# A change to a kernel

A Trainium2 kernel in raw Bass. Each change is traced through the code before it is run; then its result is given, and at the end why.

## The inputs

From the reference program:

~~~python
D_MODEL = 1024
BATCH = 1
SEQ = 512
DEPTH = 2
DEC_BATCH = 8
DEC_SEQ = 1
PAST_LEN = 256
PAGE_SIZE = 128
HEAD_DIM = 64
N_SB_HEADS = 3 * D_MODEL // (4 * HEAD_DIM)
SB_WIDTH = N_SB_HEADS * HEAD_DIM
N_CONV_CH = SB_WIDTH
N_MEM_HEADS = 4
MEM_WIDTH = N_MEM_HEADS * HEAD_DIM
MIX_WIDTH = SB_WIDTH + MEM_WIDTH
N_MEM = 256
CONV_WIDTH = 31
D_FF = 2816
N_EXPERTS = 8
TOP_K = 2
D_FF_EXPERT = 1408
Q_BLOCK = 128
SB_BIAS_INIT = -6.0
N_A_LAYERS = DEPTH // 2
N_B_LAYERS = DEPTH - N_A_LAYERS
N_DENSE = (DEPTH + 1) // 2
N_MOE = DEPTH // 2
EPS = 1e-6
kernel_name = 'yoco_conformer_stickbreaking_decoder_step'
~~~

The reference program's inputs, by name, type and shape:

~~~text
x_prompt: float32 [1, 512, 1024]
x_sample: float32 [8, 1, 1024]
mem_prompt: float32 [1, 256, 1024]
cache_k: float32 [20, 128, 12, 64]
cache_v: float32 [20, 128, 12, 64]
page_table: int32 [8, 2]
cache_mem_k: float32 [2, 8, 256, 4, 64]
cache_mem_v: float32 [2, 8, 256, 4, 64]
state_conv: float32 [1, 8, 30, 768]
w_in_a: float32 [1, 1024, 1792]
conv_w: float32 [1, 31, 768]
conv_b: float32 [1, 768]
conv_ln_g: float32 [1, 768]
conv_ln_b: float32 [1, 768]
w_out_a: float32 [1, 1024, 1024]
w_q_b: float32 [1, 1024, 1024]
w_out_b: float32 [1, 1024, 1024]
sb_bias: float32 [1, 12]
g_kv: float32 [1024]
w_kv: float32 [1024, 1536]
g_mem: float32 [2, 1024]
w_mem_kv: float32 [2, 1024, 512]
g_pre_mix: float32 [2, 1024]
g_post_mix: float32 [2, 1024]
g_pre_ffn: float32 [2, 1024]
g_post_ffn: float32 [2, 1024]
w_gate_d: float32 [1, 1024, 2816]
w_up_d: float32 [1, 1024, 2816]
w_down_d: float32 [1, 2816, 1024]
w_router: float32 [1, 1024, 8]
b_router: float32 [1, 8]
w_gate_e: float32 [1, 8, 1024, 1408]
w_up_e: float32 [1, 8, 1024, 1408]
w_down_e: float32 [1, 8, 1408, 1024]
~~~

## The kernel

This version passes the check below. Parts that the changes do not touch are left out, as marked.

~~~python
import itertools
from contextlib import ExitStack
import concourse.bass as bass
from concourse import mybir
F32 = mybir.dt.float32
F32R = mybir.dt.float32r
I32 = mybir.dt.int32
ACT = mybir.ActivationFunctionType
ALU = mybir.AluOpType
AX = mybir.AxisListType.X
P = 128
D = 1024
KD = D // P
TP = 512
# ... lines 15 to 49 left out
FN = 2
FP = FS - FN
PH = 4
TQ = T // PH
LEAD = 8
WIN = TP // PH + LEAD
NW = LEAD + 1
SUB = P // PH
NG = FP * PH
WSLOTS = 4
# ... lines 60 to 62 left out
def build(nc, a, o):
    (y_prompt, y_sample, conv_prompt, k_prompt, v_prompt, mem_k_prompt, mem_v_prompt,
     conv_sample, k_sample, v_sample) = o
    with ExitStack() as ctx:
# ... lines 67 to 81 left out
        A = 99072
# ... lines 83 to 96 left out
        cP = at("cP", [P, 2, TP], F32, A + 18432)
# ... lines 98 to 101 left out
        wring = at("wring", [P, WSLOTS, NW * P], F32, A + 48704)
        lnsq = at("lnsq", [P, FS, T], F32, A + 48704)
        ushift = at("ushift", [P, FP, PH, WIN], F32, A + 67136)
        ubn = at("ubn", [P, FN, PAST + T], F32, A + 75840)
        ubp = at("ubp", [P, 2, PH, LEAD + TQ], F32, A + 80256)
        utl = at("utl", [P, FP, 10 * PH], F32, A + 84672)
        utail = at("utail", [P, FS * P], F32, A + 85312)
        crow4 = at("crow4", [NW * PH, NG * P], F32, A + 79360)
        wcol = at("wcol", [P, NG, NW * PH], F32, A + 88384)
# ... lines 111 to 187 left out
        before = small("before", [P, P])
# ... lines 189 to 223 left out
        ps = ctx.enter_context(nc.psum_tensor("ps", [P, 8, 512], F32))
# ... lines 225 to 238 left out
        sq_ready, sq_used, root_ready, rstd_ready = map(sem, "sq_ready sq_used root_ready rstd_ready".split())
# ... lines 240 to 244 left out
        us_in, cb_in, wb_dve, wb_pool, cg, ce, ln_acc = map(sem, "us_in cb_in wb_dve wb_pool cg ce ln_acc".split())
# ... lines 246 to 257 left out
        sd_step, mb_step = map(sem, "sd_step mb_step".split())
        MEM_SS, MEM_ROOT, MEM_INV, MEM_SC = 2, 3, 4, 6
        SD_ZB, SD_ZC, SD_E, SD_L, SD_SP, SD_C, SD_X, SD_W = 1, 2, 3, 4, 5, 6, 7, 9
        MB_Z, MB_MAX, MB_E, MB_INV, MB_P, MB_T, MB_PT, MB_O, MB_OWN, MB_S = range(B + 1, B + 11)
        MB_ALL, MIX_ALL = B + 10, 3
        sb_z, sb_zc, sb_e, sb_l, sb_s, sb_hi, sb_lo, sb_c, sb_w, sb_pv = map(
            sem, "sb_z sb_zc sb_e sb_l sb_s sb_hi sb_lo sb_c sb_w sb_pv".split())
        wr_ready, lg_done, lgT, rt_root, ht_ready, rr, rr_exp, rr_m1, mask_ready, cnt_done, slots_ready, jobs_ready, io_ready = map(
            sem, "wr_ready lg_done lgT rt_root ht_ready rr rr_exp rr_m1 mask_ready cnt_done slots_ready jobs_ready io_ready".split())
        gf_in = sem("gf_in")
        rows_zero, xs_in, g0_in, gt_in = map(sem, "rows_zero xs_in g0_in gt_in".split())
        ew_in = [sem(f"ew_in{i}") for i in range(6)]
        ew_hi, ew_lo, ew_used, eg_done, eg_silu, ea_tmp, ea_hi, ea_lo = map(
            sem, "ew_hi ew_lo ew_used eg_done eg_silu ea_tmp ea_hi ea_lo".split())
        ed_done, ey_low, ey_ready, er_done, ej_hi, ys_out, ys_ready = map(
            sem, "ed_done ey_low ey_ready er_done ej_hi ys_out ys_ready".split())
        eb_free = [sem(f"eb_free{i}") for i in range(4)]
        yr_in = [sem(f"yr_in{i}") for i in range(NT + 1)]
        gp_in, f_1, f_2, f_root, f_n, f_y = map(
            sem, "gp_in f_1 f_2 f_root f_n f_y".split())
        y_out = sem("y_out")
        block = ctx.enter_context(nc.Block())
        def halves(ap):
            return ap.rearrange("p (h n) -> p h n", h=2)
        def pair(q):
            return ps[:, 2 * q:2 * q + 2, 0:HALF]
        def planes(ap):
            return ap.rearrange("p (g t) -> p g t", g=PH)
        def phased(ap):
            return ap.rearrange("p (t g) -> p g t", g=PH)
        def phased_halves(ap):
            return ap.rearrange("p (t h g) -> p h g t", h=2, g=PH // 2)
        def plane_pair(q):
# ... lines 291 to 296 stand in the diff
            return (wb_dve, WSLOTS + (n - WSLOTS) // 2 + 1) if n % 2 == 0 else (wb_pool, (n - WSLOTS) // 2 + 1)
        def window_weights(n):
            return (wring[:, n % WSLOTS, :].rearrange("p (a c) -> p a c", c=SUB),
                    wcol[:, n, :].unsqueeze(2).to_broadcast([P, NW * PH, SUB]),
                    id32[:, :].unsqueeze(1).to_broadcast([P, NW * PH, SUB]))
        def heads(ap):
            return ap.rearrange("m h d -> m (h d)")
        def row_broadcast(src, shape_ap):
            return bass.AP(tensor=src.tensor, offset=src.offset, ap=[[0, P]] + shape_ap)
        def copied_out(e, f):
            e.wait_ge(tp_free[f % 2], f // 2 + 1)
        def gain(off, k):
            return gT[:, off + k:off + k + 1]
        win, wgd, wud = a["w_in_a"][0], a["w_gate_d"][0], a["w_up_d"][0]
        xs_t = xs.rearrange("(b c) d -> b c d", c=C)
        ys_t = ys.rearrange("(b c) d -> b c d", c=C)
        DN_CUTS = [2, 2, 2, 2, 1, 1, 1]
        DN_K0 = [sum(DN_CUTS[:i]) for i in range(len(DN_CUTS))]
        seg_w = {i: TP - P * i for i in range(NT)}
        PER_JOB = KE + len(DN_CUTS)
        RAW, SPLIT = 6, 3
        assert PER_JOB % RAW == 0 and PER_JOB % SPLIT == 0 and sum(DN_CUTS) == KE
        EB = [0, 1, 6, 7]
        EB_USES = [7, 7, 6, 6]
        def eb_at(n):
            return n % 4, n // 4
        SEG_AT = {0: 0, 1: 512, 3: 896, 2: 1024}
        tap_last = {}
        PG_AT = [0, 1, 4, 7, 2, 3, 5, 6]
        KV_ROWS = [3, 3, 3, 3, 2, 2, 2, 2]
        def kv_group(m):
            return range(sum(KV_ROWS[:m]), sum(KV_ROWS[:m + 1]))
        def kv_fill(n):
# ... lines 330 to 336 left out
        def _(e):
# ... lines 338 to 373 left out
            for s in range(PH):
                e.dma_start(crow4[5 - s:5 - s + CW, :].rearrange("k (q s c) -> k q s c", s=PH, c=SUB)[:, :, s, :], tapw)\
                    .then_inc(us_in, 16)
# ... lines 377 to 396 left out
            def shift(k):
                e.wait_ge(tile_free[1], M_IN // 2 + FN + k + 1)
                e.wait_ge(us_in, 16 * PH + 256 * k)
                for q in range(PH):
                    for s in range(PH):
                        e.dma_start(ushift[SUB * s:SUB * s + SUB, k, q, :], ubp[SUB * q:SUB * q + SUB, k % 2, s, 0:WIN])\
                            .then_inc(us_in, 16)
            def unshift(k):
                e.wait_ge(ce, k + 1)
                if k:
                    e.wait_ge(cb_in, 256 * k)
                for q in range(PH):
                    for b in range(PH):
                        g = PH - 1 - b
                        e.dma_start(cT[SUB * q:SUB * q + SUB, FN + k, g * TQ:g * TQ + TP // PH],
                                    cP[SUB * b:SUB * b + SUB, k % 2, q * P:(q + 1) * P]).then_inc(cb_in, 16)
# ... lines 413 to 582 left out
        def _(e):
# ... lines 584 to 610 left out
                e.tensor_tensor(out=wlo[:, s, :], in0=raw[:, s, :], in1=whi[:, s, :].bitcast(F32), op=ALU.subtract).then_inc(w_lo, 1)
            def lo_of_at(c, i, n):
                s = c % 2
                e.wait_ge(w_hi, i * n + (c + 1))
                e.tensor_tensor(out=wlo[:, s, :], in0=raw[:, s, :], in1=whi[:, s, :].bitcast(F32), op=ALU.subtract).then_inc(w_lo, 1)
            def lo_tiles(t0, ks):
                for n, k in enumerate(ks):
                    t = t0 + n
                    e.wait_ge(hi_ready, t + 1)
                    e.tensor_tensor(out=hl[:, k, :], in0=tmp[:, t % NTMP, :],
                                           in1=hh[:, k, :].bitcast(F32), op=ALU.subtract)\
                     .then_inc(tmp_used, 1)
            lo_of(0)
            for k in range(KD):
                t = T_N0 + k
                e.wait_ge(hi_ready, t + 1)
                e.tensor_tensor(out=planes(hl[:, k, :]), in0=phased(tmp[:, t % NTMP, :]),
                                in1=planes(hh[:, k, :].bitcast(F32)), op=ALU.subtract).then_inc(tmp_used, 1)
            for g in range(U_MEM, U_IN):
                lo_of(g + 1)
            e.wait_ge(mkv_out, 64)
            e.memset(ubn[:, :, 0:PAST], 0.0).then_inc(u_zero, 1)
            e.memset(ubp[:, :, :, 0:LEAD], 0.0).then_inc(u_zero, 1)
            with e.Fori(0, 3) as i:
                for j in range(2):
                    lo_of_at(U_IN + j + 1, i, 2)
            lo_of(U_OUTA)
            e.wait_ge(tile_done, M_IN)
            e.memset(memA.pdp[:, :, :], 0.0).then_inc(wp_zero, 1)
            e.wait_ge(sel_ready, 5)
            copied_out(e, TP_W)
            copied_out(e, TP_W + 1)
            for n in range(WSLOTS + 1, NG, 2):
# ... lines 644 to 650 stand in the diff
            for g in range(U_OUTA + 1, U_GU):
                lo_of(g + 1)
            def lo_hidden(i, j):
                e.wait_ge(ga_hi, i * 2 + (j + 1))
                e.tensor_tensor(out=actl[:, bass.ds(i * 2 + j, 1), :], in0=tmp[:, 2 + j:3 + j, :],
                                       in1=acth[:, bass.ds(i * 2 + j, 1), :].bitcast(F32), op=ALU.subtract).then_inc(ga_lo, 1)
            with e.Fori(0, KF // 2) as i:
                for j in range(2):
                    lo_of_at(U_GU + j + 1, i, 2)
                    lo_hidden(i, j)
            with e.Fori(0, 2) as i:
                for j in range(6):
                    lo_of_at(U_DN + j + 1, i, 6)
            with e.Fori(0, 3) as i:
                for j in range(2):
                    lo_of_at(U_KV + j + 1, i, 2)
            for g in range(U_Q, U_OUTB - 1):
                lo_of(g + 1)
            copied_out(e, TP_KV + 18)
            copied_out(e, TP_KV + 19)
            e.dma_start(v_prompt[0].rearrange("(i p) h d -> p i (h d)", p=P), vtok[:, :, :]).then_inc(kv_out, 16)
            e.dma_start(k_prompt[0].rearrange("(i p) h d -> p i (h d)", p=P), ktok[:, :, :]).then_inc(kv_out, 16)
            e.dma_start(v_sample.rearrange("b s h d -> b (s h d)"), kvdec[0:B, 0, :]).then_inc(kv_out, 16)
            e.dma_start(k_sample.rearrange("b s h d -> b (s h d)"), kvdec[0:B, 1, :]).then_inc(kv_out, 16)
            e.wait_ge(qd_out, 32)
            e.memset(wpad[0][:, :], 0.0).then_inc(wp_zero, 1)
            e.memset(wpad[1][:, :], 0.0).then_inc(wp_zero, 1)
            e.wait_ge(sb_c, NH)
            e.memset(memB.pdp[:, :, :], 0.0).then_inc(wp_zero, 1)
            for g in range(U_OUTB - 1, U_END - 1):
                lo_of(g + 1)
            e.wait_ge(tile_done, M_END)
            e.iota(ioe[:, :, :], pattern=[[0, NT + 1], [1, E]], base=-E, channel_multiplier=0).then_inc(io_ready, 1)
# ... lines 684 to 724 left out
        def _(e):
            def hi_of(g):
# ... lines 727 to 730 left out
                e.activation(whi[:, s, :], raw[:, s, :], ACT.Copy).then_inc(w_hi, 1)
            def hi_of_at(c, i, n):
# ... lines 733 to 735 left out
                e.activation(whi[:, s, :], raw[:, s, :], ACT.Copy).then_inc(w_hi, 1)
            def hi_tile(t, k):
                e.wait_ge(tmp_ready, t + 1)
                e.activation(hh[:, k, :], tmp[:, t % NTMP, :], ACT.Copy).then_inc(hi_ready, 1)
# ... lines 740 to 745 left out
            def root(n):
                e.wait_ge(sq_used, SUM_END[n])
                e.activation(halves(rstd[:, :]), ps[:, 4:6, 0:HALF], ACT.Sqrt, scale=1.0 / D, bias=eps[:, :])\
                 .then_inc(root_ready, 1)
# ... lines 750 to 753 left out
                             accum_out=ms[:, i:i + 1]).then_inc(mem_step, 1)
            e.wait_ge(mem_step, MEM_SS)
            e.activation(ms[:, 2:4], ms[:, 0:2], ACT.Sqrt, scale=1.0 / D, bias=eps[:, :]).then_inc(mem_step, 1)
            copied_out(e, TP_X + KD - 1)
            copied_out(e, TP_X + KD)
            for k in range(KD):
                square(S_X0 + k, x[:, k, :])
            root(0)
            for layer in range(2):
                for k in range(KD):
                    copied_out(e, TP_MEM + k // 2)
                    e.activation(hmh[:, layer, k, :], mT[:, k, :], ACT.Copy, scale=gain(G_MEM + 8 * layer, k))\
                     .then_inc(hm_hi, 1)
            hi_of(0)
            for k in range(KD):
                t = T_N0 + k
                e.wait_ge(tmp_ready, t + 1)
                e.activation(planes(hh[:, k, :]), phased(tmp[:, t % NTMP, :]), ACT.Copy).then_inc(hi_ready, 1)
            for g in range(U_MEM, U_IN):
                hi_of(g + 1)
            with e.Fori(0, 3) as i:
                for j in range(2):
                    hi_of_at(U_IN + j + 1, i, 2)
                    e.wait_ge(tile_free[1], i * 2 + (M_IN // 2 + j - 1))
                    e.wait_ge(tile_done, i * 4 + (M_IN + 2 * j + 1))
                    e.activation(halves(tmp[:, j, :]), pair(0), ACT.Sigmoid).then_inc(tile_free[0], 1)
            hi_of(U_OUTA)
            for t in range(FM):
                e.wait_ge(tile_done, M_QM + t + 1)
                e.activation(phased_halves(qmA[:, t, :]), plane_pair(t), ACT.Copy, scale=HD ** -0.5).then_inc(tile_free[t], 1)
            def conv_evict(k):
                e.wait_ge(cg, PH * (k + 1))
                if k == 0:
# ... lines 787 to 793 stand in the diff
                e.activation(planes(hh[:, k, :])[:, :, 0:TP // PH], phased(src), ACT.Copy).then_inc(mix_hi, 1)
            def weights(m, g):
                e.wait_ge(mp_max, g + 1)
                for i in range(NT):
                    e.activation(m.p[:, g % 2, i, :], ps[:, i // 2, (i % 2) * NMEM:(i % 2 + 1) * NMEM],
                                 ACT.Exp, bias=stm[:, g % 2, i:i + 1], accum_out=sts[:, g % 2, i:i + 1]).then_inc(mp_e, 1)
            def turned(m, g):
                e.wait_ge(mp_t, g + 1)
                e.wait_ge(mp_o, g)
                e.activation(m.pT[:, 0, :], ps[:, 4, :], ACT.Copy).then_inc(mp_pT, 1)
            def decode_weights(m, q, done):
# ... lines 805 to 810 stand in the diff
                e.activation(utail[0:PAST + B, lo * P:hi * P], ps[0:PAST + B, 6 + f % 2, 0:(hi - lo) * P], ACT.Copy)\
                 .then_inc(tp_free[f % 2], 1)
            e.wait_ge(tp_done, TP_MA + 1)
            e.activation(memA.kT[:, :, :].rearrange("p f n -> p (f n)"), ps[:, 4, :], ACT.Copy).then_inc(tp_free[TP_MA % 2], 1)
            e.wait_ge(tp_done, TP_MA + 2)
            e.activation(qrowA[0:B, :], ps[0:B, 5, 0:NMEM], ACT.Copy).then_inc(tp_free[(TP_MA + 1) % 2], 1)
# ... lines 817 to 830 stand in the diff
            turned(memA, 3)
            e.wait_ge(mp_o, 2)
            mix_high_planes(FS, ps[:, 6, :])
            for k in range(FS):
                e.wait_ge(ln_xc, k + 1)
                e.activation(planes(lnsq[:, k, :]), conv_out(k), ACT.Square).then_inc(ln_sq, 1)
            e.wait_ge(mp_o, 4)
            mix_high_planes(FS + 1, ps[:, 7, :])
            e.wait_ge(ln_sum, 2)
            e.activation(halves(rstd[:, :]), ps[:, 0:2, 0:HALF], ACT.Sqrt, scale=1.0 / (FS * P), bias=eps[:, :])\
             .then_inc(ln_root, 1)
            e.wait_ge(mb_step, MB_S)
            for c in range(FM):
                ins = e.activation(planes(hh[:, FS + c, :])[:, :, TP // PH:TQ],
                                   ps[:, 3, 64 + c * B:64 + c * B + B].rearrange("p (t g) -> p g t", g=PH), ACT.Copy)
            ins.then_inc(mix_hi, 1)
            e.preload_act_table(ACT.Silu)
            for k in range(FS):
                t = T_MIXA + k
                e.wait_ge(ln_y, k + 1)
                e.wait_ge(tmp_used, t - NTMP + 1)
                e.activation(planes(tmp[:, t % NTMP, :]), conv_out(k), ACT.Silu, scale=gT[:, G_LNG + k:G_LNG + k + 1],
                             bias=gT[:, G_LNB + k:G_LNB + k + 1]).then_inc(tmp_ready, 1)
                hi_tile(t, k)
            def y_squares(q0, tile0, y, ks):
                for k in ks:
                    e.wait_ge(tile_free[k % 2], (tile0 + k) // 2 + 1)
                    square(q0 + 2 + k, y[:, k, :])
            def x_hi(off, k):
                e.activation(hh[:, k, :], x[:, k, :], ACT.Copy, scale=gain(off, k)).then_inc(n_hi, 1)
            def x_squares(q0, x0, off=None):
                for k in range(KD):
# ... lines 863 to 879 left out
            def hidden(i, j):
# ... lines 881 to 883 left out
                e.activation(acth[:, bass.ds(i * 2 + j, 1), :], tmp[:, 2 + j:3 + j, :], ACT.Copy).then_inc(ga_hi, 1)
# ... lines 885 to 900 left out
            with e.Fori(0, 2) as i:
                e.dma_start(ysz[:, bass.ds(i * YFILL, YFILL), :],
                            zero[:, 0:256].unsqueeze(1).to_broadcast([P, YFILL, 256])).then_inc(rows_zero, 16)
                for j in range(6):
# ... lines 905 to 910 left out
                    e.activation(whi[:, c % 2, :], raw[:, c % 2, :], ACT.Copy).then_inc(w_hi, 1)
# ... lines 912 to 932 left out
            for m in range(KD):
                if m % 2 == 0 and m < KD - 2:
                    hi_of(U_Q + m // 2 + 1)
                for n in kv_group(m):
                    if n % 2 == 0:
                        f, dst, src = kv_fill(n)
                        e.wait_ge(tp_done, f + 1)
                        e.activation(dst, src, ACT.Copy).then_inc(tp_free[f % 2], 1)
            e.preload_act_table_set("natural_log_exp_and_others")
            for h in range(NH + 2):
# ... lines 943 to 957 left out
                if h < NH:
                    e.wait_ge(sb_s, h + 1)
                    e.activation(sph[h % 2][:, :], sp[h % 2][:, :], ACT.Copy).then_inc(sb_hi, 1)
                if h == 0:
                    for n in range(2):
                        f = TP_QR + n
                        e.wait_ge(tp_done, f + 1)
                        e.activation(qrow[0:B, 512 * n:512 * n + 512], ps[0:B, 6 + f % 2, :], ACT.Copy)\
# ... lines 966 to 983 left out
            e.activation(memB.kT[:, :, :].rearrange("p f n -> p (f n)"), ps[:, 4, :], ACT.Copy).then_inc(tp_free[f % 2], 1)
# ... lines 985 to 997 left out
            e.activation(hh[:, 0:FS, TP:T], ps[:, 2, 0:FS * B].rearrange("p (f b) -> p f b", b=B), ACT.Copy).then_inc(mix_hi, 1)
            turned(memB, MH + 3)
            e.wait_ge(mb_step, MB_ALL + MB_S)
            e.activation(hh[:, FS:KD, TP:T], ps[:, 2, 64:64 + FM * B].rearrange("p (f b) -> p f b", b=B), ACT.Copy)\
# ... lines 1002 to 1015 left out
            for n in range(5):
# ... lines 1017 to 1019 left out
                e.activation(xtk[0:r, i, c], ps[0:r, 6 + f % 2, :], ACT.Copy).then_inc(tp_free[f % 2], 1)
# ... lines 1021 to 1031 left out
            def expert_hi(j, u):
# ... lines 1033 to 1043 left out
                e.activation(ewh[:, s, 0:n], eraw[:, u % RAW, 0:n], ACT.Copy).then_inc(ew_hi, 1)
            def rows_hi(c, filled):
                e.wait_ge(er_done, filled)
                e.activation(ejx[:, 2 * c:2 * c + 2, 0, :],
                             ps[:, EB[eb_at(2 * KE + c)[0]], 0:2 * C].rearrange("p (k n) -> p k n", k=2),
                             ACT.Copy).then_inc(ej_hi, 1)
            def expert_act(j):
                for u in range(PER_JOB):
# ... lines 1052 to 1058 left out
                    if 2 <= u <= KE + 1:
# ... lines 1060 to 1063 left out
                        e.activation(ea[:, v, 0:C], eat[:, v % 2, :], ACT.Copy).then_inc(ea_hi, 1)
# ... lines 1065 to 1078 left out
            for i in range(NT + 2):
                if i <= NT:
                    n = P if i < NT else B
                    e.wait_ge(yr_in[i], 32)
                    e.activation(fo[0:n, i, :], yr[0:n, i, 0, :], ACT.Copy, scale=gate[0:n, 0, i:i + 1]).then_inc(f_1, 1)
# ... lines 1084 to 1092 left out
        def _(e):
# ... lines 1094 to 1098 left out
            def inverse(n):
                e.wait_ge(root_ready, n + 1)
# ... lines 1101 to 1137 left out
            for n in range(2):
                f = TP_W + n
                copy_out(f, wcol[:, 8 * n:8 * n + 8, :].rearrange("p q k -> p (q k)"), ps[:, bank(f), 0:8 * NW * PH])
# ... lines 1141 to 1153 left out
            def build(n):
                if n >= WSLOTS:
                    e.wait_ge(cg, n - WSLOTS + 1)
                dst, taps_, own = window_weights(n)
                e.tensor_tensor(out=dst, in0=taps_, in1=own, op=ALU.mult).then_inc(wb_dve, 1)
# ... lines 1159 to 1161 left out
            for n in range(WSLOTS):
                build(n)
# ... lines 1164 to 1185 left out
            def conv_decode():
                e.tensor_copy(udec[:, 0:FN, :, PAST:CW], ubn[:, :, PAST + TP:PAST + T].unsqueeze(3)).then_inc(ud_new, 1)
                e.wait_ge(ud_new, FP)
                e.tensor_copy(udec[:, FN:FS, :, PAST:CW], utl[:, :, 8 * PH:10 * PH].unsqueeze(3)).then_inc(ud_new, 1)
                e.wait_ge(ud_new, FP + 2)
# ... lines 1191 to 1254 left out
                e.wait_ge(wp_zero, zeroed)
                e.tensor_copy(m.pdp[:, :, :].rearrange("p m (b c) -> p m b c", b=B)[:, :, :, 0:MH],
                              ps[:, q, 0:64].rearrange("p (m b h) -> p m b h", m=MT, b=B)).then_inc(mb_step, 1)
            def decode_own(m, src, done):
                e.wait_ge(mb_step, done + MB_O)
                e.tensor_tensor(m.mask[:, :].rearrange("p (h d) -> p h d", d=HD), src.rearrange("p (h d) -> p h d", d=HD),
                                own4[0:32, :].unsqueeze(2).to_broadcast([32, MH, HD]), ALU.mult).then_inc(mb_step, 1)
            def decode_low(q, hi):
                e.wait_ge(mix_hi, hi)
                e.tensor_tensor(hl[:, FS:KD, TP:T], ps[:, q, 64:64 + FM * B].rearrange("p (f b) -> p f b", b=B),
                                hh[:, FS:KD, TP:T].bitcast(F32), ALU.subtract).then_inc(mix_lo, 1)
            def decode_low_planes(q, hi):
                e.wait_ge(mix_hi, hi)
                for c in range(FM):
                    ins = e.tensor_tensor(planes(hl[:, FS + c, :])[:, :, TP // PH:TQ],
                                          ps[:, q, 64 + c * B:64 + c * B + B].rearrange("p (t g) -> p g t", g=PH),
                                          planes(hh[:, FS + c, :].bitcast(F32))[:, :, TP // PH:TQ], ALU.subtract)
                ins.then_inc(mix_lo, 1)
            e.wait_ge(u_zero, 3)
            for p in range(FS):
                e.wait_ge(tile_free[0], M_IN // 2 + p + 1)
                e.wait_ge(tile_done, M_IN + 2 * p + 2)
                k = p - FN
                if p < FN:
                    dst = phased_halves(ubn[:, p, PAST:PAST + T])
                else:
                    dst = ubp[:, k % 2, :, LEAD:LEAD + TQ].rearrange("p (h g) t -> p h g t", h=2)
                    if k >= 2:
                        e.wait_ge(us_in, 16 * PH + 256 * (k - 1))
                        e.wait_ge(ud_new, k - 1)
                e.tensor_tensor(dst, plane_pair(1), tmp[:, p % 2, :].rearrange("p (h g t) -> p h g t", h=2, g=PH // 2), ALU.mult)\
                 .then_inc(tile_free[1], 1)
                e.wait_ge(tile_free[1], M_IN // 2 + p + 1)
# ... lines 1288 to 1316 stand in the diff
            e.wait_ge(cv, tap_last[1])
            e.wait_ge(cd_sum, 2)
# ... lines 1319 to 1325 stand in the diff
            sum_tile(4, 3)
            turned(memA, 3)
            sum_tile(5, 4)
            e.wait_ge(ln_sum, 1)
            e.tensor_scalar(halves(mean[:, :]), ps[:, 0:2, 0:HALF], 1.0 / (FS * P), None, ALU.mult).then_inc(ln_mean, 1)
            e.wait_ge(ln_mean, 1)
            for k in range(FS):
                if k < FN:
                    ins = e.tensor_tensor(conv_out(k), conv_out(k), planes(mean[:, :]), ALU.subtract)
                else:
                    ins = e.scalar_tensor_tensor(out=conv_out(k), in0=conv_out(k), scalar=conv_bias(k), in1=planes(mean[:, :]),
                                                 op0=ALU.add, op1=ALU.subtract)
                ins.then_inc(ln_xc, 1)
            for k in range(1, FS):
                e.wait_ge(ln_sq, k + 1)
                if k > 1:
                    e.wait_ge(ln_used, k - 1)
                e.tensor_tensor(acc2, lnsq[:, 0, :] if k == 1 else acc2, lnsq[:, k, :], ALU.add).then_inc(ln_used, 1)
            e.wait_ge(sel_ready, 5)
            decode_own(memA, ps[0:32, 3, NMEM:2 * NMEM], 0)
            mix_low_planes(FS, ps[:, 6, :], 1)
            mix_low_planes(FS + 1, ps[:, 7, :], 2)
            e.wait_ge(ln_root, 1)
            e.reciprocal(rstd[:, :], rstd[:, :]).then_inc(ln_rstd, 1)
            decode_low_planes(3, 3)
            e.wait_ge(ln_rstd, 1)
            for k in range(FS):
                e.tensor_tensor(conv_out(k), conv_out(k), planes(rstd[:, :]), ALU.mult).then_inc(ln_y, 1)
            def out_tiles(tile0, y, n=KD, in_phases=False):
                for k in range(n):
                    e.wait_ge(tile_done, tile0 + k + 1)
                    if in_phases:
                        ins = e.tensor_copy(phased_halves(y[:, k, :]), plane_pair(k % 2))
# ... lines 1359 to 1671 left out
        def _(e):
# ... lines 1673 to 1681 left out
            def sum_squares(q, first, last):
                e.wait_ge(sq_ready, q + 1)
                for h in range(2):
                    ins = e.matmul(ps[:, 4 + h, 0:HALF], ones[:, :], sq[:, q % 2, h * HALF:(h + 1) * HALF],
                                   start=first, stop=last, skip_group_check=True)
                ins.then_inc(sq_used, 1)
                return ins
            def sum_all(q0, n, inst):
                if inst:
                    e.wait_ge(root_ready, inst)
                for k in range(n):
                    sum_squares(q0 + k, k == 0, k == n - 1)
            def open_sums(inst):
                e.wait_ge(root_ready, inst)
                for h in range(2):
                    e.matmul(ps[:, 4 + h, 0:HALF], ones[:, :], zero[:, :], start=True, stop=False,
                             skip_group_check=True)
# ... lines 1699 to 1701 left out
            def three(dst, w_hi_, w_lo_, x_hi, x_lo, first, last, check=False):
                e.matmul(dst, w_hi_, x_hi, start=first, stop=False, skip_group_check=check)
                e.matmul(dst, w_hi_, x_lo, start=False, stop=False, skip_group_check=check)
                return e.matmul(dst, w_lo_, x_hi, start=False, stop=last, skip_group_check=check)
# ... lines 1706 to 1730 left out
            def sum_x(q, k):
                e.wait_ge(sq_ready, q + 1)
                for h in range(2):
                    ins = e.matmul(ps[:, 4 + h, 0:HALF], ones[:, :], y_mix[:, k, h * HALF:(h + 1) * HALF], start=(k == 0),
                                   stop=(k == KD - 1), skip_group_check=True)
                ins.then_inc(sq_used, 1)
            def first_chunk(g, m, n0, q0, inst):
# ... lines 1738 to 1741 left out
                e.wait_ge(root_ready, inst)
# ... lines 1743 to 1757 left out
                f = TP_X + k
                fill(f, [(bank(f)[:, i * P:(i + 1) * P], xtok[:, i, k * P:(k + 1) * P]) for i in range(NT)])
            f = TP_X + KD
            fill(f, [(bank(f)[:, k * B:(k + 1) * B], xdec[0:B, k * P:(k + 1) * P]) for k in range(KD)])
            e.wait_ge(mem_step, MEM_SC)
            for c in range(4):
                f = TP_MEM + c
                fill(f, [(bank(f)[:, (2 * k + i) * P:(2 * k + i + 1) * P], memtok[:, i, (2 * c + k) * P:(2 * c + k + 1) * P])
                         for k in range(2) for i in range(MT)])
            e.wait_ge(us_in, 16 * PH)
            for n in range(2):
                f = TP_W + n
                w = NW * PH
                fill(f, [(bank(f)[:, w * q:w * q + w], crow4[:, (8 * n + q) * P:(8 * n + q + 1) * P]) for q in range(8)])
            sum_all(S_X0, KD, 0)
            for g in range(4):
                e.wait_ge(w_lo, g + 1)
                e.wait_ge(hm_lo, KD * (g // 2 + 1))
                for t in range(MT):
                    m = 2 * g + t
                    if m >= 2:
                        e.wait_ge(tile_free[t], m // 2)
                    for k in range(KD):
                        c = slice(t * P, (t + 1) * P)
                        wv = slice(k * 2 * P, (k + 1) * 2 * P)
                        ins = three(ps[:, 2 * t, 0:NMEM], hmh[:, g // 2, k, c], hml[:, g // 2, k, c],
                                    whi[:, g % 2, wv], wlo[:, g % 2, wv], k == 0, k == KD - 1)
                    ins.then_inc(tile_done, 1)
            e.wait_ge(state_in, 32)
            for c in range(3):
                f = TP_ST + c
                fill(f, [(bank(f)[:, 240 * h + 120 * i:240 * h + 120 * i + 120],
                          sttok[0:4 * PAST, i, (2 * c + h) * P:(2 * c + h + 1) * P]) for h in range(2) for i in range(2)])
# ... lines 1791 to 1796 stand in the diff
                f = TP_UT + n
# ... lines 1798 to 1815 stand in the diff
                    e.wait_ge(mp_e, NT * g)
                for i in range(NT):
                    ins = e.matmul(ps[:, i // 2, (i % 2) * NMEM:(i % 2 + 1) * NMEM], q[r, c, i * P:(i + 1) * P],
                                   m.kT[r, g % MH // 2, :], start=True, stop=True)
                ins.then_inc(mp_s, 1)
            def turn(m, g):
                e.wait_ge(mp_p, NT * (g + 1))
                if g % MH:
                    e.wait_ge(mp_pT, 2 * g)
                for i in range(MT):
                    for t in range(NT):
                        ins = e.transpose(ps[:, 4 + i, t * P:(t + 1) * P], m.p[:, g % 2, t, i * P:(i + 1) * P], ident[:, :])
                ins.then_inc(mp_t, 1)
            def mem_values(m, g):
                s, h = g % 2, g % MH
                e.wait_ge(mp_pT, 2 * (g + 1))
                for i in range(MT):
                    ins = e.matmul(ps[64 * s:64 * s + 64, 6 + h // 2, :], m.vtok[:, i, h * HD:(h + 1) * HD], m.pT[:, i, :],
                                   start=(i == 0), stop=(i == MT - 1))
                ins.then_inc(mp_o, 1)
            def decode_scores(m, q, done):
                e.wait_ge(mb_step, done + B)
                for i in range(MT):
                    ins = e.transpose(ps[0:32, q, i * P:(i + 1) * P], m.z[:, i, :, :].rearrange("p b h -> p (b h)"), ident[:, :])
                ins.then_inc(mb_step, 1)
            def decode_turn(m, q, done):
                e.wait_ge(mb_step, done + MB_P)
                for i in range(MT):
                    ins = e.transpose(ps[:, q, 32 * i:32 * i + 32], m.pd[:, i * P:(i + 1) * P], ident[0:32, 0:32])
                ins.then_inc(mb_step, 1)
            def decode_values(m, dst, done, landed):
                e.wait_ge(mb_step, done + MB_PT)
                e.wait_ge(mv_in, landed)
                for b in range(B):
                    for i in range(MT):
                        ins = e.matmul(dst, m.pdp[:, i, 32 * b:32 * b + 32], m.vc[:, b, i, :],
                                       start=(b == 0 and i == 0), stop=(b == B - 1 and i == MT - 1))
                ins.then_inc(mb_step, 1)
            def decode_pick(m, q, done):
                e.wait_ge(mb_step, done + MB_OWN)
                for c in range(FM):
                    ins = e.matmul(ps[:, q, 64 + B * c:64 + B * c + B], m.mask[:, c * P:(c + 1) * P], seq4[0:32, :],
# ... lines 1858 to 1864 stand in the diff
                e.wait_ge(tile_free[t], M_OUTA // 2)
            fill(TP_MA + 1, [(ps[0:B, 5, c * P:(c + 1) * P], qmA[:, c, TP:T]) for c in range(FM)])
            copied_out(e, TP_MA)
            def ln_sums(src):
                for h in range(2):
# ... lines 1870 to 1895 stand in the diff
            e.wait_ge(ln_acc, FS - 1)
            ln_sums(tmp[:, 2, :])
            mem_values(memA, 3)
            decode_values(memA, ps[0:32, 3, NMEM:2 * NMEM], 0, 16 * B)
            e.wait_ge(ln_mean, 1)
            e.wait_ge(ln_used, FS - 1)
            ln_sums(tmp[:, 3, :])
            decode_pick(memA, 3, 0)
            def out_projection(u0, tile0, q0, ks, ready, inst):
                e.wait_ge(*ready[0])
                open_sums(inst)
                for g in range(4):
                    def sums(t):
                        if t == 0:
                            sum_squares(q0 + 2 * g, False, False)
                            sum_squares(q0 + 2 * g + 1, False, False)
                    chunk_tiles(u0 + g, tile0 + 2 * g, 0, 0, 0, ks, ready if g == 0 else None, between=sums)
                close_sums(q0 + 8)
            e.wait_ge(ln_root, 1)
            out_projection(U_OUTA, M_OUTA, S_YA, MIX_A, [(mix_lo, MIX_ALL)] * FM + inputs(T_MIXA, range(FS)), 1)
            first_chunk(U_GU, M_GU, N_FFN, S_XA, 2)
            e.wait_ge(tile_free[0], M_GU // 2 + 1)
            chunk_tiles(U_GU + 1, M_GU + 2, 0, 0, 0)
            with e.Fori(1, KF // 2) as i:
                for j in range(2):
                    chunk_tiles(U_GU + j, M_GU + 2 * j, i, 2, 4)
            open_sums(3)
            e.wait_ge(ga_lo, KF)
            with e.Fori(0, 2) as i:
                for c in range(2):
                    for r in range(3):
                        g = U_DN + 3 * c + r
# ... lines 1928 to 1937 left out
                        if r == 0:
                            for t in range(2):
                                e.wait_ge(sq_ready, i * 4 + (S_YF + 2 * c + t + 1))
                                for h in range(2):
                                    ins = e.matmul(ps[:, 4 + h, 0:HALF], ones[:, :], sq[:, t, h * HALF:(h + 1) * HALF],
                                                   start=False, stop=False, skip_group_check=True)
# ... lines 1944 to 1967 left out
            for h in range(NH + 2):
                if h < NH:
# ... lines 1970 to 1973 left out
                    for i in (0, 1, 3, 2):
                        ins = e.matmul(segment(z, i), kT[r, c, i * P:(i + 1) * P], qT[r, c, i * P:TP],
                                       start=(i != 3), stop=False, skip_group_check=True)
                    for i in range(NT):
                        ins = e.matmul(z[:, SEG_AT[i]:SEG_AT[i] + P], eye[:, :], future[:, :], start=False, stop=False,
                                       skip_group_check=True)
# ... lines 1980 to 1984 left out
                if 1 <= h <= NH:
                    g = h - 1
                    z = flat[:, 1536 * (g % 2):1536 * (g % 2) + SEG]
                    for part, ready in ((sph, sb_hi), (spl, sb_lo)):
                        e.wait_ge(ready, g + 1)
                        for i in (0, 1, 3, 2):
                            ins = e.matmul(segment(z, i), negtri[:, :], segment(part[g % 2], i), start=False, stop=False,
                                           skip_group_check=True)
                            for n in range(i + 1, NT):
                                ins = e.matmul(segment(z, i, (n - i) * P), negone[:, :], segment(part[g % 2], n),
                                               start=False, stop=False, skip_group_check=True)
                    ins.then_inc(sb_c, 1)
                if h >= 2:
# ... lines 1998 to 2005 left out
                    for i in range(NT):
                        ins = e.matmul(ps[r, 6 + c % 2, i * P:TP], vtok[:, i, g * HD:(g + 1) * HD], segment(wt[g % 2], i),
                                       start=(i == 0), stop=(i == NT - 1), skip_group_check=True)
                    ins.then_inc(sb_pv, 1)
                if h == NH:
                    e.wait_ge(sd_step, SD_SP)
                    e.matmul(ps[:, 0, 0:96], negtri[:, :].bitcast(F32), zd[:, 1, 0:96], start=True, stop=False,
                             skip_group_check=True)
                    e.matmul(ps[:, 0, 0:96], negone[:, :].bitcast(F32), zd[:, 1, 96:192], start=False, stop=False,
                             skip_group_check=True)
                    e.matmul(ps[:, 0, 96:192], negtri[:, :].bitcast(F32), zd[:, 1, 96:192], start=False, stop=True,
                             skip_group_check=True).then_inc(sd_step, 1)
            def values(ns):
                e.wait_ge(sd_step, SD_W)
                for n in ns:
                    e.wait_ge(pg_in[n], 64)
                    for g in range(NPG):
                        for c in range(2):
                            ins = e.matmul(ps[0:96, 2 + c, 0:6 * HD], wpad[g][:, 96 * n:96 * n + 96],
                                           pgs[:, PG_AT[n], g, 6 * HD * c:6 * HD * (c + 1)], start=(n == 0 and g == 0),
                                           stop=(n == B - 1 and g == NPG - 1), skip_group_check=True)
# ... lines 2027 to 2051 left out
            for f in range(FS):
                ins = e.matmul(ps[:, 2, B * f:B * f + B], dmask[0:96, f * P:(f + 1) * P], seq12[0:96, :],
                               start=(f == 0), stop=(f == FS - 1), skip_group_check=True)
# ... lines 2055 to 2063 left out
            def logits(ks):
                for k in ks:
                    e.wait_ge(x_ready, X_P2 + k + 1)
                    for h in range(2):
                        ins = e.matmul(ps[0:E, h, 0:HALF], wr[:, k, :], x[:, k, h * HALF:(h + 1) * HALF],
                                       start=(k == 0), stop=(k == KD - 1), skip_group_check=True)
# ... lines 2070 to 2084 left out
            e.matmul(ps[:, 5, 0:(NT + 1) * E], before[:, :], msk, start=True, stop=False, skip_group_check=True)
            for n in range(1, NT + 2):
                ins = e.matmul(ps[:, 5, n * E:(NT + 2) * E], ones[:, :], msk[:, 0:(NT + 2 - n) * E], start=False,
                               stop=(n == NT + 1), skip_group_check=True)
# ... lines 2089 to 2117 left out
            with e.Fori(0, nj) as j:
                for u in range(PER_JOB):
                    s = u % SPLIT
                    e.wait_ge(ew_lo, j * PER_JOB + (RAW + u + 1))
                    if u < KE:
# ... lines 2123 to 2126 left out
                        for t in range(2):
                            eb_wait(j, 2 * u + t)
                            q = EB[eb_at(2 * u + t)[0]]
                            for k in range(KD):
                                o = k * 2 * P + t * P
                                e.matmul(ps[:, q, 0:2 * C], ewh[:, s, o:o + P],
                                         ejx[:, k, :, :].rearrange("p h n -> p (h n)"), start=(k == 0),
                                         stop=(k == KD - 1), skip_group_check=True)
                                ins = e.matmul(ps[:, q, C:2 * C], ewl[:, s, o:o + P], ejx[:, k, 0, :], start=False,
                                               stop=(k == KD - 1), skip_group_check=True)
# ... lines 2137 to 2139 left out
                    else:
# ... lines 2141 to 2143 left out
                        for i in range(n):
# ... lines 2145 to 2147 left out
                            for c in range(4):
# ... lines 2149 to 2152 left out
                                else:
                                    e.matmul(dst, both, whm, start=(k == 0), stop=(k == KE - 1), skip_group_check=True)
                                    ins = e.matmul(ps[0:CB, 2 + c, :], ea[:, k, P:C], wlm, start=False,
                                                   stop=(k == KE - 1), skip_group_check=True)
# ... lines 2157 to 2159 left out
def kernel(**inputs):
# ... lines 2161 to 2170 left out
    build(nc, args, outs)
    r = _run(nc, [arrays], core_ids=[0])
    return tuple(r.results[0][f"out_{i}"] for i in range(len(_OUTS)))
~~~

## The check

Each version is built for the chip and then run in the instruction-level simulator with its race detector on. The run must end, and the outputs must be finite and agree with the reference within bounds. A version can fail by a data race, a semaphore race, a deadlock, NaN or inf, wrong values, a read of memory that it has not written, or a refusal by the build. The simulator fills memory that was never written with NaN and refuses most reads of bytes that still belong to an earlier tile.

## Change 1, to the kernel above

~~~diff
--- before.py
+++ after.py
@@ -291,6 +291,7 @@
             return pair(q).rearrange("p h (g t) -> p h g t", g=PH // 2)
         def conv_out(k):
             return phased(cT[:, k, :]) if k < FN else planes(cT[:, k, :])
+        CONV_BANK = [4, 5, 2, 2]
         def built(n):
             if n < WSLOTS:
                 return wb_dve, n + 1
@@ -644,7 +645,7 @@
                 e.wait_ge(cg, n - WSLOTS + 1)
                 dst, taps, own = window_weights(n)
                 e.tensor_tensor(out=dst, in0=taps, in1=own, op=ALU.mult).then_inc(wb_pool, 1)
-                if n == WSLOTS + 1:
+                if n == NG // 2 + 1:
                     lo_of(U_OUTA + 1)
             e.wait_ge(mb_step, MB_O)
             lo_tiles(T_MIXA, range(FS))
@@ -787,7 +788,7 @@
                     e.wait_ge(cd, 5)
                 if k >= 2:
                     e.wait_ge(cb_in, 256 * (k - 1))
-                e.activation(cP[:, k % 2, :], ps[:, 2, :], ACT.Copy).then_inc(ce, 1)
+                e.activation(cP[:, k % 2, :], ps[:, CONV_BANK[k], :], ACT.Copy).then_inc(ce, 1)
             def mix_high(k, src):
                 e.activation(hh[:, k, 0:TP], src, ACT.Copy).then_inc(mix_hi, 1)
             def mix_high_planes(k, src):
@@ -805,6 +806,8 @@
                 e.wait_ge(mb_step, done + MB_MAX)
                 e.activation(m.pd[:, :], ps[0:32, q, 0:NMEM], ACT.Exp, bias=smd[0:32, 0:1], accum_out=smd[0:32, 1:2])\
                  .then_inc(mb_step, 1)
+            conv_evict(0)
+            conv_evict(1)
             for n, (lo, hi) in enumerate(((0, 4), (4, 6))):
                 f = TP_UT + n
                 e.wait_ge(tp_done, f + 1)
@@ -817,14 +820,12 @@
             weights(memA, 0)
             weights(memA, 1)
             turned(memA, 0)
-            conv_evict(0)
             hi_of(U_OUTA + 1)
             weights(memA, 2)
+            conv_evict(2)
             turned(memA, 1)
-            conv_evict(1)
             weights(memA, 3)
             turned(memA, 2)
-            conv_evict(2)
             decode_weights(memA, 3, 0)
             e.preload_act_table(ACT.Sqrt)
             conv_evict(3)
@@ -1288,29 +1289,30 @@
                 if k >= 0:
                     e.tensor_copy(phased(utl[:, k, :]), ubp[:, k % 2, :, LEAD + TQ - 10:LEAD + TQ]).then_inc(ud_new, 1)
                 conv_taps(13)
+            build(4)
             conv_decode()
+            build(6)
+            build(8)
             maxima(0)
+            build(10)
             shares(memA, 0)
-            build(4)
             maxima(1)
             turned(memA, 0)
             shares(memA, 1)
-            build(6)
             e.wait_ge(qm_in, 16)
             e.wait_ge(mc_in, 64)
             mem_scores(memA, 0, 0)
             mem_scores(memA, 2, 0)
             maxima(2)
             turned(memA, 1)
-            build(8)
+            build(12)
             shares(memA, 2)
             e.wait_ge(mc_in, 16 * B)
             mem_scores(memA, 4, 0)
             mem_scores(memA, 6, 0)
-            build(10)
             maxima(3)
+            build(14)
             turned(memA, 2)
-            build(12)
             shares(memA, 3)
             decode_max(3, 0)
             e.wait_ge(cv, tap_last[0])
@@ -1319,7 +1321,6 @@
             e.wait_ge(cd, 5)
             sum_tile(1, 0)
             sum_tile(2, 1)
-            build(14)
             decode_shares(memA, 0)
             sum_tile(3, 2)
             decode_turned(memA, 3, 0, 1)
@@ -1791,6 +1792,20 @@
             with e.Fori(0, 3) as i:
                 for j in range(2):
                     chunk_tiles(U_IN + j, M_IN + 2 * j, i, 2, 4, ready=inputs(T_N0) if j == 0 else None)
+            def conv_group(*ns):
+                for n in ns:
+                    k, q = n // PH, n % PH
+                    if q == 0:
+                        e.wait_ge(us_in, 16 * PH + 256 * (k + 1))
+                        if k == FP - 1:
+                            e.wait_ge(ce, k)
+                    e.wait_ge(*built(n))
+                    for i in range(NW):
+                        ins = e.matmul(ps[:, CONV_BANK[k], q * P:(q + 1) * P], wring[:, n % WSLOTS, i * P:(i + 1) * P],
+                                       ushift[:, k, q, i:i + P], start=(i == 0), stop=(i == NW - 1), skip_group_check=True)
+                    ins.then_inc(cg, 1)
+            e.wait_ge(root_ready, 1)
+            conv_group(*range(2 * PH))
             chunk_tiles(U_QM, M_QM, 0, 0, 0)
             e.wait_ge(tile_free[1], M_QM // 2)
             for n, (lo, hi) in enumerate(((0, 4), (4, 6))):
@@ -1798,18 +1813,6 @@
                 e.wait_ge(ud_new, hi - FN)
                 fill(f, [(bank(f)[0:PAST + B, (c - lo) * P:(c - lo + 1) * P],
                           ubn[:, c, TP:PAST + T] if c < FN else utl[:, c - FN, 2:10 * PH]) for c in range(lo, hi)])
-            def conv_group(*ns):
-                for n in ns:
-                    k, q = n // PH, n % PH
-                    if q == 0:
-                        e.wait_ge(us_in, 16 * PH + 256 * (k + 1))
-                        if k:
-                            e.wait_ge(ce, k)
-                    e.wait_ge(*built(n))
-                    for i in range(NW):
-                        ins = e.matmul(ps[:, 2, q * P:(q + 1) * P], wring[:, n % WSLOTS, i * P:(i + 1) * P],
-                                       ushift[:, k, q, i:i + P], start=(i == 0), stop=(i == NW - 1), skip_group_check=True)
-                    ins.then_inc(cg, 1)
             def mem_scores(m, q, c0, g):
                 c, r = c0 + g % MH // 2, slice(64 * (g % 2), 64 * (g % 2) + 64)
                 if g % MH:
@@ -1858,7 +1861,7 @@
                                    start=(c == 0), stop=(c == FM - 1), skip_group_check=True)
                 ins.then_inc(mb_step, 1)
             e.wait_ge(mk_in, 32)
-            e.wait_ge(root_ready, 1)
+            e.wait_ge(ce, 2)
             fill(TP_MA, [(ps[:, 4, (2 * c + i) * P:(2 * c + i + 1) * P], memA.ktok[:, i, c * P:(c + 1) * P])
                          for c in range(FM) for i in range(MT)])
             for t in range(2):
@@ -1870,26 +1873,22 @@
                     ins = e.matmul(ps[:, h, 0:HALF], ones[:, :], src[:, h * HALF:(h + 1) * HALF], start=True, stop=True)
                 ins.then_inc(ln_sum, 1)
             mem_scores(memA, qmA, 0, 0)
-            conv_group(0, 1)
+            conv_group(8, 9)
             mem_scores(memA, qmA, 0, 1)
-            conv_group(2)
+            conv_group(10)
             turn(memA, 0)
-            conv_group(3)
             mem_values(memA, 0)
             mem_scores(memA, qmA, 0, 2)
-            conv_group(4, 5)
+            conv_group(11)
             turn(memA, 1)
-            conv_group(6)
+            conv_group(12)
             mem_values(memA, 1)
-            conv_group(7)
             mem_scores(memA, qmA, 0, 3)
-            conv_group(8, 9)
+            conv_group(13, 14)
             turn(memA, 2)
-            conv_group(10)
             decode_scores(memA, 3, 0)
-            conv_group(11, 12, 13)
+            conv_group(15)
             decode_turn(memA, 3, 0)
-            conv_group(14, 15)
             mem_values(memA, 2)
             turn(memA, 3)
             e.wait_ge(mp_e, NT * MH)
~~~

### Trace

1. The hunks, in order.
 - `CONV_BANK = [4, 5, 2, 2]` gives the PSUM bank for each phased convolution tile k. It was bank 2 throughout.
 - Pool: `lo_of(U_OUTA + 1)` moves from after build 5 to after build 9 (`NG // 2 + 1` with NG = 16).
 - ACT `conv_evict` reads `CONV_BANK[k]` into `cP[:, k % 2]`, incrementing `ce`.
 - ACT: evicts 0 and 1 move ahead of the `utail` copies. Evict 2 now follows `weights(memA, 2)`.
 - DVE: builds 4 to 14 move (`wring` slots, `wb_dve`, waits on `cg`).
 - PE: `conv_group` is defined earlier and groups 0 to 7 run before the QM chunk. The `ce` wait is kept only for k = 3, and `root_ready` 1 moves ahead of the groups.
 - PE: `wait_ge(ce, 2)` goes before the TP_MA fill. Groups 8 to 15 are respread.

2. Banks 4 and 5 at groups 0 to 7. Their former user is `sum_all(S_X0, KD, 0)`, which writes `ps[:, 4 + h]`, read by `root(0)` with `root_ready` +1 on the Sqrt itself. PE waits `root_ready` 1 immediately before `conv_group(*range(2 * PH))`. The mem tiles before it use banks 0 and 2, and the IN and QM tiles use `pair(0)` and `pair(1)`, banks 0 to 3. Groups 0-3 fill bank 4, and 4-7 fill bank 5. Each quarter opens with `start` and closes before the next opens. The Trainium skill says that `first_mm` clears bits, not data, so finished quarters survive.

3. Are banks 4 and 5 read before reuse? `fill(TP_MA, ...)` writes bank 4 and TP_MA+1 writes `ps[0:B, 5]`. Both stand after `wait_ge(ce, 2)`, and `ce` 2 is the completion of evict 1, which follows evict 0 on ACT, a FIFO engine. `turn(memA, 0)` writes banks 4 and 5 after `mp_p`, which depends on `weights`, which stands behind the ACT copies of both fills. Closed.

4. Bank 2 for k = 2 has no `ce` wait. Its previous content is the QM tile in `pair(1)`, and PE waits `tile_free[t] >= M_OUTA // 2` for both t before `mem_scores(memA, qmA, 0, 0)`, hence before group 8. No earlier conv tile lies there any more. For k = 3, group 12 waits `ce >= 3`, the eviction of k = 2. Closed.

5. Can PE finish groups 0 to 7 before QM? Group 0 needs `us_in >= 320` and build 0. Group 4 needs `us_in >= 576`, shift(1), and `wb_dve >= 5`, which is `build(4)` (waiting `cg >= 1`). Could the sync queue hold shift(1) behind `unshift(0)`, now dependent on QM? Its call order is left out. However, DVE at p = 5 (k = 3) waits `us_in >= 64 + 512`, and PE waits `tile_free[1] >= M_QM // 2`, which needs p = 5, before the TP_UT fills. In the passing order evict 0 sat after `weights`, hence after those fills. So shift(1) could not stand behind `unshift(0)` there. That closes it.

6. Builds 5 and 7 on Pool wait `cg >= 2` and 4. Before them Pool needs `lo_of(U_OUTA)`, `tile_done >= M_IN`, `sel_ready >= 5` and the TP_W copies. ACT issues `hi_of(U_OUTA)` before it waits for `M_QM` tiles, so it does not itself sit behind QM. Who raises `sel_ready` to 5, and the inner wait of `hi_of`, are left out; nothing printed ties either to QM. Build 6 on DVE stands behind `conv_decode()`, whose printed waits, `ud_new` FP and FP + 2, are met by DVE's own increments (4 from the loop, 2 from the copies). Its tail is left out.

7. ACT's evict 0: `wait_ge(cg, 4)`, then `cd` 5. ACT first evicts QM, which follows group 7 on PE, so `cg` is 8. PE needs no `ce` before finishing QM and the two TP_UT fills. `fill` n = 1 uses the other slot, so ACT may sit in evict 0 meanwhile. `cd` 5 is not raised by the printed Pool, ACT or PE code. DVE waits for it too, with no printed producer after `conv_decode`, which still runs before `maxima(0)`. Whether `cP[:, 1]` shares bytes with a buffer live at this earlier time lies in the left-out layout. Evict 1 stands behind the `cd` 5 wait and behind QM. `unshift` writes `cT` only after `ce`, again after QM. No printed reader is endangered.

8. Slots of `wring`. Build n waits `cg >= n - 3`, meaning group n - 4 has completed. DVE order is 4, 6, 8, 10, 12, 14, giving `wb_dve` 5 to 10. `built(8)` asks for 7, correct. Pool gives 5, 7, 9 as `wb_pool` 1, 2, 3, and `built(9)` asks for 3, correct. Last: `built(15)` asks for 6, the sixth Pool build. Builds 8 (`cg` 5), 10 (`cg` 7) and Pool 9 (`cg` 6) are satisfied by groups that precede QM.

9. Could Pool's stop in `lo_of(U_OUTA + 1)` hold group 11? It needs ACT `hi_of(U_OUTA + 1)`, after `turned(memA, 0)`. That needs `mp_t` 1 from `turn(memA, 0)`, which PE issues after scores 1 and group 10. Group 10 needs DVE build 10, placed before `shares(memA, 0)` and dependent only on `maxima(0)`. Then Pool builds 11 with `cg >= 8`. PE reaches group 11 after values 0 and scores 2, neither needing Pool. At the old place, after build 5, the same `lo_of` would have held build 7 behind a post-QM event, which explains the move. Closed.

10. Middle of the chain, group 12. It needs build 12 and `ce` 3. Build 12 stands after DVE `maxima(2)` (scores 2) and `turned(memA, 1)` (`mp_t` 2 from turn 1, issued before group 12), with `cg >= 9`. `ce` 3 needs ACT `weights(2)`, `cg >= 12` (group 11) and `cb_in >= 256`, unshift(0) after `ce` 1. Evict 2 precedes `turned(memA, 1)` on ACT. PE asks for that only in `mem_values(memA, 1)`, after group 12. No cycle.

11. The end. Group 13: Pool `cg >= 10`. Group 14: build 14 after `maxima(3)`, which needs scores 3, issued before group 13, and `cg >= 11`. ACT `weights(3)` follows `turned(1)`. `turn(memA, 2)` follows group 14 and needs `shares(2)`, already past on DVE. DVE `turned(2)` follows build 14. Group 15: Pool `cg >= 12`. `decode_turn` needs MB_P through `decode_max`, ACT `decode_weights` and `decode_shares`. ACT gets there after `turned(2)`, whose `mp_o` 2 came from values 1. Evict 3 waits `cg` 16 and `cb_in` 512, with unshift(1) free from `ce` 2. No cycle.

12. `lnsq` overlays `wring` at A + 48704. ACT writes it after evict 3, so after `cg` 16, with all builds consumed. `utail` is written later than before, with the same `tp_free` increments. Its readers are not printed.

13. Weighing. The riskiest new access is conv data in banks 4 and 5, closed by `root_ready` 1 in front and `ce` 2 behind. The riskiest new ordering is groups 4 to 7 before QM, closed by the existing p = 5 wait on `us_in` and by `hi_of(U_OUTA)` preceding the QM evictions. The remaining doubt is the hidden body of `conv_decode`, `sel_ready` and the `cP` overlay. The printed lines show no fault, so the forecast is a pass.

Verdict before the run: it passes the check (chance of passing: 84 in 100).

### Result

The version passed the check. It also gave the right result on a Trainium2 chip.

## Why change 1 passed

A near version deadlocked:

~~~text
DeadlockException: Deadlock detected!
simulate(): machine quiescent with 15 timeline(s) still parked — deadlock:
  Core 0: ACT waits for DVE, DVE waits for PE, PE waits for ACT.
  The program has branches, so an instruction said to be still to come may never run.
  Core 0: ACT is stuck at I-2042 (Activation, kernel.py:799): mp_max (Sem160) is 3 and must be >= 4. DVE I-3449 (TensorReduce, kernel.py:1233) would add 1, but DVE is stuck at it; 4 more instructions would add to it.
[cut]
~~~

From that version to this one:

~~~diff
--- before.py
+++ after.py
@@ -823,8 +823,8 @@
             hi_of(U_OUTA + 1)
             weights(memA, 2)
+            conv_evict(2)
             turned(memA, 1)
             weights(memA, 3)
             turned(memA, 2)
-            conv_evict(2)
             decode_weights(memA, 3, 0)
             e.preload_act_table(ACT.Sqrt)
~~~

The place most easily broken is bank 2, which `CONV_BANK` gives to both k = 2 and k = 3. On PE, group 12 waits `e.wait_ge(ce, k)` with k = 3. It stands before `mem_values(memA, 1)` and `mem_scores(memA, qmA, 0, 3)`. On ACT, `conv_evict(2)` stands right after `weights(memA, 2)`, so its needs (`cg` 12 from group 11, `cb_in` 256 from the first unshift) are met by work ahead of group 12, and `ce` reaches 3.

The near version put `conv_evict(2)` after `turned(memA, 2)`, behind `weights(memA, 3)`. That call waits `mp_max` 4, which `maxima(3)` on DVE raises only after the fourth `mem_scores`. PE holds those scores behind group 12 and `ce` 3. The message shows this ring: ACT stuck with `mp_max` at 3 needing 4, DVE stuck at the TensorReduce that would add it, DVE waiting for PE and PE for ACT. PE's own wait is cut from the message; the code makes it likely group 12's `ce`.

The rule comes from the code, with the message agreeing: the eviction that frees a bank must precede, on its in-order queue, every wait that depends on PE work issued after the bank's next fill.

The trace in hindsight. The forecast was right. Step 10 decided it: it placed `conv_evict(2)` after `weights(memA, 2)` and before `turned(memA, 1)`, and found that everything it needs precedes group 12. The recount agrees: `cg` 12, `cb_in` 256, `ce` 3, and build 12 on `cg` 9. 

Step 5 inferred the order of shift and unshift calls from waits, because the call order is left out. Steps 6, 7 and 12 left open `sel_ready`, the producer of `cd` 5, the tail of `conv_decode`, the `cP` overlay and the readers of `utail`. The pass shows that none of these fails the check, without showing the lines that protect them.

To carry over. When two tiles in turn share a PSUM bank and the eviction is moved along an in-order queue, check that no wait ahead of the eviction needs work that PE issues after the second tile's first matmul.
